# A change to a kernel

A Trainium2 kernel in raw Bass. Each change is traced through the code before it is run; then its result is given, and at the end why.

## The inputs

From the reference program:

~~~python
D_MODEL = 1024
BATCH = 1
SEQ = 1024
DEPTH = 1
RET_HEADS = 4
RET_HEAD_DIM = 128
RET_WIDTH = RET_HEADS * RET_HEAD_DIM
RET_CHUNK = 128
SWA_Q_HEADS = 8
SWA_KV_HEADS = 2
SWA_HEAD_DIM = 64
SWA_WIDTH = SWA_Q_HEADS * SWA_HEAD_DIM
SWA_KV_WIDTH = SWA_KV_HEADS * SWA_HEAD_DIM
WINDOW = 128
MIX_WIDTH = RET_WIDTH + SWA_WIDTH
IN_COLS = 4 * RET_WIDTH + SWA_WIDTH + 2 * SWA_KV_WIDTH
ROPE_THETA = 10000.0
PEER_HEADS = 8
PEER_N_KEYS = 128
PEER_N_EXPERTS = PEER_N_KEYS * PEER_N_KEYS
PEER_QUERY_DIM = 256
PEER_HALF = PEER_QUERY_DIM // 2
PEER_TOPK = 16
PEER_TOKEN_BLOCK = 128
LN_EPS = 1e-5
GN_EPS = 1e-6
ALPHA = (2.0 * DEPTH) ** 0.25
BETA = (8.0 * DEPTH) ** -0.25
NEG_INF = -1e30
kernel_name = "hymba_retnet_swa_peer_deepnorm"
_drawn_inputs = setup_inputs
def setup_inputs(seed: int = 0) -> dict:
    key = jax.random.key(seed)
    ks = jax.random.split(key, 13)
    f32 = jnp.float32
    col_scale = jnp.concatenate([
        jnp.ones((2 * RET_WIDTH,), f32),
        jnp.full((RET_WIDTH,), BETA, f32),
        jnp.ones((RET_WIDTH,), f32),
        jnp.ones((SWA_WIDTH + SWA_KV_WIDTH,), f32),
        jnp.full((SWA_KV_WIDTH,), BETA, f32),
    ])
    x = jax.random.normal(ks[0], (BATCH, SEQ, D_MODEL), f32)
    w_in = jax.random.normal(ks[1], (DEPTH, D_MODEL, IN_COLS), f32) * (D_MODEL ** -0.5) * col_scale
    ret_gn_w = 1.0 + 0.02 * jax.random.normal(ks[2], (DEPTH, RET_WIDTH), f32)
    swa_sinks = 0.5 * jax.random.normal(ks[3], (DEPTH, SWA_Q_HEADS), f32)
    w_out = jax.random.normal(ks[4], (DEPTH, MIX_WIDTH, D_MODEL), f32) * (MIX_WIDTH ** -0.5) * BETA
    ln1_w = 1.0 + 0.02 * jax.random.normal(ks[5], (DEPTH, D_MODEL), f32)
    ln1_b = 0.02 * jax.random.normal(ks[6], (DEPTH, D_MODEL), f32)
    w_pq = jax.random.normal(ks[7], (DEPTH, D_MODEL, PEER_HEADS * PEER_QUERY_DIM), f32) * (D_MODEL ** -0.5)
    peer_sub_keys = jax.random.normal(ks[8], (DEPTH, PEER_HEADS, 2, PEER_N_KEYS, PEER_HALF), f32) * (PEER_HALF ** -0.5)
    peer_u = jax.random.normal(ks[9], (DEPTH, PEER_N_EXPERTS, D_MODEL), f32) * (D_MODEL ** -0.5) * BETA
    peer_v = jax.random.normal(ks[10], (DEPTH, PEER_N_EXPERTS, D_MODEL), f32) * BETA
    ln2_w = 1.0 + 0.02 * jax.random.normal(ks[11], (DEPTH, D_MODEL), f32)
    ln2_b = 0.02 * jax.random.normal(ks[12], (DEPTH, D_MODEL), f32)
    return {"x": x, "w_in": w_in, "ret_gn_w": ret_gn_w, "swa_sinks": swa_sinks, "w_out": w_out,
            "ln1_w": ln1_w, "ln1_b": ln1_b, "w_pq": w_pq, "peer_sub_keys": peer_sub_keys,
            "peer_u": peer_u, "peer_v": peer_v, "ln2_w": ln2_w, "ln2_b": ln2_b}
def setup_inputs(seed=0):
    import zlib
    import numpy as np
    out = dict(_drawn_inputs(seed))
    spreads = {}
    factors = {'ret_gn_w': 5.7, 'swa_sinks': 8.0, 'ln2_w': 2.829, 'ln2_b': 2.887}
    for name, (base, spread) in spreads.items():
        noise = np.random.default_rng([zlib.crc32(name.encode()), seed]).standard_normal(out[name].shape)
        drawn = base * np.exp(spread * noise) if base else spread * noise
        out[name] = __import__('jax').numpy.asarray(drawn.astype(out[name].dtype))
    for name, factor in factors.items():
        out[name] = (out[name] * factor).astype(out[name].dtype)
    return out
~~~

## The kernel

This version passes the check below. Parts that the changes do not touch are left out, as marked.

~~~python
from contextlib import ExitStack
import numpy as np
import concourse.bass as bass
from concourse import mybir
F32 = mybir.dt.float32
F32R = mybir.dt.float32r
U32 = mybir.dt.uint32
ACT = mybir.ActivationFunctionType
ALU = mybir.AluOpType
AX = mybir.AxisListType
P = 128
D = 1024
T = 1024
KT = D // P
TB = T // P
RH, RD = 4, 128
RW = RH * RD
QH, KVH, SD = 8, 2, 64
G = QH // KVH
SW, SKV = QH * SD, KVH * SD
COLS = 4 * RW + SW + 2 * SKV
ALPHA = 2.0 ** 0.25
LN_EPS, GN_EPS = 1e-5, 1e-6
PH, NK, TOPK = 8, 128, 16
PAIRS = 2 * PH
NEG = -1e30
LOWEST = -3.0e38
GROUP = 4
GT = 32
NG = NK // GROUP
GB = 2
DB = TB - GB
DT = DB * P
UB = 3
ZB = TB - UB
ZT = ZB * P
def bc(ap, axis, n):
    v = ap.unsqueeze(axis)
    shape = list(v.shape)
    shape[axis] = n
    return v.to_broadcast(shape)
def wait(eng, sem, value):
    if not isinstance(value, int) or value > 0:
        eng.wait_ge(sem, value)
def turns(eng, n, turn, last=1):
    turn(0)
    with eng.Fori(1, n - last) as i:
        turn(i)
    for i in range(n - last, n):
        turn(i)
class Chain:
    def __init__(self, eng, sem):
        self.eng, self.sem, self.n = eng, sem, 0
    def link(self, ins):
        self.n += 1
        ins.then_inc(self.sem, 1)
        self.eng.wait_ge(self.sem, self.n)
    def restart(self):
        self.eng.wait_ge(self.sem, self.n)
        self.eng.sem_clear(self.sem)
        self.n = 0
def memory(nc, ctx):
    def sb(name, shape, dt=F32):
        return ctx.enter_context(nc.sbuf_tensor(name, shape, dt))
    def bank(name):
        return ctx.enter_context(nc.psum_tensor(name, [P, 512], F32))
    def sem(name):
        return ctx.enter_context(nc.semaphore(name))
    return sb, bank, sem
def project(nc, d):
    chunks = [("rot", 0, 512), ("rot", 512, 512), ("copy", 1024, 512), ("silu", 1536, 512),
              ("rot64", 2048, 512), ("kv", 2560, 256)]
    NB = 4
    OUT = 3
    with ExitStack() as ctx:
        sb, bank, sem = memory(nc, ctx)
        x_raw = sb("x_raw", [P, KT, T])
        x_hi = sb("x_hi", [P, KT, T], F32R)
        x_lo = sb("x_lo", [P, KT, T], F32R)
        w_raw = sb("w_raw", [P, KT, 512])
        w_hi = sb("w_hi", [P, 2, KT, 512], F32R)
        w_lo = sb("w_lo", [P, 2, KT, 512], F32R)
        rope = sb("rope", [P, TB, 2, RD // 2])
        rope64 = sb("rope64", [P, TB, 2, SD // 2])
        t_cos = sb("t_cos", [P, 512])
        t_sin = sb("t_sin", [P, 512])
        res = sb("res", [P, OUT, 512])
        ps = [bank(f"pp{i}") for i in range(NB)]
        x_here = [sem(f"x_here{k}") for k in range(KT)]
        w_here = [sem(f"w_here{k}") for k in range(KT)]
        rope_here = sem("rope_here")
        x_his, x_los = sem("x_his"), sem("x_los")
        w_his, w_los = sem("w_his"), sem("w_los")
        tile_done = sem("tile_done")
        res_act, res_dve = sem("res_act"), sem("res_dve")
        stored = [sem(f"stored{i}") for i in range(OUT)]
        own = sem("own_dve1")
        spent = [*x_here, *w_here, rope_here, x_his, x_los, w_his, w_los, tile_done, res_act, res_dve, *stored, own]
        tiles = [(c, tb) for c in range(len(chunks)) for tb in range(TB)]
        by_act = [chunks[c][0] in ("copy", "silu") for c, _ in tiles]
        def finished(n):
            return (res_act, sum(by_act[:n + 1])) if by_act[n] else (res_dve, n + 1 - sum(by_act[:n + 1]))
        with nc.Block() as block:
            @block.sync
            def _(sp):
                sp.dma_start(rope[:], d["rope"]).then_inc(rope_here, 16)
                sp.dma_start(rope64[:], d["rope64"]).then_inc(rope_here, 16)
                for k in range(KT):
                    sp.dma_start(x_raw[:, k], d["xT"][:, k]).then_inc(x_here[k], 16)
                    sp.dma_start(w_raw[:, k], d["w_in"][:, k, 0:512]).then_inc(w_here[k], 16)
                for n, (c, tb) in enumerate(tiles):
                    if tb == 0 and c + 1 < len(chunks):
                        _, c0, w = chunks[c + 1]
                        for k in range(KT):
                            sp.wait_ge(w_los, c * KT + k + 1)
                            sp.dma_start(w_raw[:, k, 0:w], d["w_in"][:, k, c0:c0 + w]).then_inc(w_here[k], 16)
                    _, c0, w = chunks[c]
                    sp.wait_ge(*finished(n))
                    sp.dma_start(d["proj"][tb * P:(tb + 1) * P, c0:c0 + w],
                                 res[:, n % OUT, 0:w]).then_inc(stored[n % OUT], 16)
                for i in range(OUT):
                    sp.wait_ge(stored[i], 16 * len(range(i, len(tiles), OUT)))
            @block.tensor
            def _(pe):
                for n, (c, tb) in enumerate(tiles):
                    w = chunks[c][2]
# ... lines 127 to 143 left out
                def split_w(c, k):
                    w = chunks[c][2]
                    act.wait_ge(w_here[k], 16 * (c + 1))
                    if c >= 2:
                        act.wait_ge(tile_done, TB * (c - 1))
                    nc.scalar.activation(w_hi[:, c % 2, k, 0:w], w_raw[:, k, 0:w], ACT.Copy).then_inc(w_his, 1)
# ... lines 150 to 163 left out
            def _(pool):
                for c, (_, _, w) in enumerate(chunks):
                    for k in range(KT):
                        pool.wait_ge(w_his, c * KT + k + 1)
                        nc.gpsimd.tensor_tensor(w_lo[:, c % 2, k, 0:w], w_raw[:, k, 0:w],
                                                w_hi[:, c % 2, k, 0:w].bitcast(F32), ALU.subtract).then_inc(w_los, 1)
# ... lines 170 to 172 left out
                def rotate(src, out, cos, sin, heads, half):
                    n = heads * 2 * half
                    s4 = src.rearrange("p (h a f) -> p h a f", h=heads, a=2)
                    c4 = t_cos[:, 0:n].rearrange("p (h a f) -> p h a f", h=heads, a=2)
                    n4 = t_sin[:, 0:n].rearrange("p (h a f) -> p h a f", h=heads, a=2)
                    o4 = out.rearrange("p (h a f) -> p h a f", h=heads, a=2)
                    cosb = bc(bc(cos, 1, 2), 1, heads)
                    sinb = bc(bc(sin, 1, 2), 1, heads)
                    nc.vector.tensor_tensor(c4, s4, cosb, ALU.mult)
                    chain.link(nc.vector.tensor_tensor(n4, s4, sinb, ALU.mult))
                    chain.link(nc.vector.tensor_tensor(o4[:, :, 0], c4[:, :, 0], n4[:, :, 1], ALU.subtract))
                    return nc.vector.tensor_tensor(o4[:, :, 1], c4[:, :, 1], n4[:, :, 0], ALU.add)
# ... lines 185 to 209 left out
class Ahead:
    def __init__(self, nc, ctx):
# ... lines 212 to 218 left out
        self.rows = [self.carve(D)]
        self.picked = self.carve(UB, PH * TOPK).bitcast(U32)
        self.picked_g, self.z_rows = self.carve(UB, PH * TOPK), self.carve(UB, PH * TOPK)
        self.taken = 0
        self.wq_raw = [self.carve(KT, P) for _ in range(2)]
# ... lines 224 to 229 left out
    def carve(self, *shape):
        n = int(np.prod(shape))
        piece = self.room[:, self.taken:self.taken + n]
        self.taken += n
        names = "abc"[:len(shape)]
        return piece.rearrange(f"p ({' '.join(names)}) -> p {' '.join(names)}", **dict(zip(names, shape)))
def attend(nc, d, hT_hi, hT_lo, room, spent):
    with ExitStack() as ctx:
# ... lines 238 to 268 left out
        RQ, RK, SQ, SK = b[3], b[4], b[5], b[0]
        RS, Y, KV = b[4], b[5], b[4]
        PV, YT, MIX, HT = b[0], b[1:3], b[6:8], b[6:8]
# ... lines 272 to 290 left out
        def parts(i):
            return not (isinstance(i, int) and i == TB), not (isinstance(i, int) and i == 0)
        with nc.Block() as block:
            @block.sync
            def _(sp):
                proj = d["proj"].rearrange("(n p) c -> n p c", p=P)
                x = d["x"].rearrange("(n p) c -> n p c", p=P)
                def load_qk(i):
                    for c in (slice(0, 2 * RW), slice(4 * RW, COLS - SKV)):
                        sp.dma_start(pj[:, c], proj[i][:, c]).then_inc(qk_here, 16)
                def load_v(i):
                    for c in (slice(2 * RW, 4 * RW), slice(COLS - SKV, COLS)):
                        sp.dma_start(pj[:, c], proj[i][:, c]).then_inc(v_here, 16)
                def load_wo(k):
                    sp.dma_start(wo_raw[k % 4][:], d["w_out"][:, k]).then_inc(wo_here[k % 4], 16)
                def turn(i):
                    front, back = parts(i)
                    more = front and not (isinstance(i, int) and i == TB - 1)
                    if more:
                        sp.wait_ge(ret_s, i + 1)
# ... lines 311 to 345 left out
                def project_out(i, a):
                    c = slice(a * 512, (a + 1) * 512)
                    for k in range(KT):
                        nc.tensor.matmul(MIX[a][:], yT_hi[:, k], wo_hi[:, k, c], start=(k == 0), stop=False)
                        nc.tensor.matmul(MIX[a][:], yT_hi[:, k], wo_lo[:, k, c], start=False, stop=False)
                        last = nc.tensor.matmul(MIX[a][:], yT_lo[:, k], wo_hi[:, k, c],
                                                start=False, stop=(k == KT - 1))
                    last.then_inc(mixed, 1)
# ... lines 354 to 439 left out
                def split_wo(ks):
                    for k in ks:
                        act.wait_ge(wo_here[k % 4], 16 * (k // 4 + 1))
                        nc.scalar.activation(wo_hi[:, k], wo_raw[k % 4][:], ACT.Copy).then_inc(wo_his, 1)
# ... lines 444 to 476 left out
                def split_wo(ks):
                    for k in ks:
                        pool.wait_ge(wo_his, k + 1)
                        nc.gpsimd.tensor_tensor(wo_lo[:, k], wo_raw[k % 4][:], wo_hi[:, k].bitcast(F32),
                                                ALU.subtract).then_inc(wo_los, 1)
# ... lines 482 to 607 left out
class TopK:
    def __init__(self, nc, ctx, room):
        sb = memory(nc, ctx)[0]
        self.nc = nc
        self.places = sb("places", [P, TOPK])
        room.taken = room.AFTER_WQ
        self.s_cp = room.carve(2, 2, NK)
        self.s_left = room.carve(2, NK)
        self.cand, self.cand_left = room.carve(TOPK, TOPK), room.carve(TOPK * TOPK)
        self.pick = room.carve(2, 2 * TOPK, TOPK)
        assert room.taken <= room.LOADED
        self.top = sb("top", [P, 2, TOPK])
        self.ab = sb("ab", [P, 2, 2, TOPK], U32)
        self.top_i = sb("top_i", [P, 2, 2, PH, TOPK], U32)
        self.best, self.pos = sb("best", [P, 2, PH, TOPK]), sb("pos", [P, 2, PH, TOPK], U32)
        self.gap, self.gap_e = sb("gap", [P, 2, PH, TOPK]), sb("gap_e", [P, 2, PH, TOPK])
        self.gap_sum, self.gap_r = sb("gap_sum", [P, PH]), sb("gap_r", [P, PH])
        self.found = sb("found", [P, 2, 3, PH, TOPK])
    def top16(self, link, values, left, out, index):
        nc = self.nc
        link(nc.vector.max(out[:, 0:8], values))
        nc.vector.max_index(index[:, 0:8], out[:, 0:8], values)
        link(nc.vector.match_replace(left, out[:, 0:8], values, LOWEST))
        link(nc.vector.max(out[:, 8:16], left))
        link(nc.vector.max_index(index[:, 8:16], out[:, 8:16], left))
    def side(self, link, p, b, h, scores):
        self.top16(link, scores, self.s_left[:, p], self.top[:, p], self.top_i[:, b % 2, p, h])
    def pairs(self, link, b, h):
        nc = self.nc
        link(nc.vector.tensor_tensor(self.cand[:], bc(self.top[:, 0], 2, TOPK), bc(self.top[:, 1], 1, TOPK), ALU.add))
        self.top16(link, self.cand[:].rearrange("p a b -> p (a b)"), self.cand_left[:],
                   self.best[:, b % 2, h], self.pos[:, b % 2, h])
    def gaps(self, b):
        best = self.best[:, b % 2]
        return self.nc.vector.tensor_tensor(self.gap[:, b % 2], best, bc(best[:, :, 0], 2, TOPK), ALU.subtract)
    def names(self, link, b, two):
        nc = self.nc
# ... lines 645 to 647 left out
        link(nc.vector.tensor_scalar(self.ab[:, 1], pos, 15, None, ALU.bitwise_and))
        link(nc.vector.tensor_tensor(self.pick[:], bc(self.ab[:].rearrange("p a h k -> p a (h k)"), 3, TOPK),
                                     bc(bc(self.places[:], 1, 2 * TOPK), 1, 2), ALU.is_equal))
        for a in range(2):
            pick = self.pick[:, a].rearrange("p (h k) c -> p h k c", k=TOPK)
            last = nc.vector.tensor_tensor(pick, pick, bc(self.top_i[:, b % 2, a, hs], 2, TOPK), ALU.mult)
        link(last)
        link(nc.vector.tensor_reduce(self.found[:, b % 2, 0:2, hs, :].rearrange("p a h k -> p a (h k)"),
                                     self.pick[:], AX.X, ALU.add))
    def exp(self, b):
        return self.nc.scalar.activation(self.gap_e[:, b % 2], self.gap[:, b % 2], ACT.Exp)
    def gates(self, link, b):
        nc = self.nc
        link(nc.vector.tensor_reduce(self.gap_sum[:], self.gap_e[:, b % 2], AX.X, ALU.add))
        link(nc.vector.reciprocal(self.gap_r[:], self.gap_sum[:]))
        link(nc.vector.tensor_tensor(self.found[:, b % 2, 2], self.gap_e[:, b % 2], bc(self.gap_r[:], 2, TOPK), ALU.mult))
class ExpertTiles:
    def __init__(self, nc, ctx):
        sb, _, sem = memory(nc, ctx)
        self.ident, self.iota = sb("ident4", [P, P]), sb("iota", [P, P])
        self.u_raw = [sb(f"u_raw{e}", [P, KT, P]) for e in range(2)]
        self.u_hi = [sb(f"u_hi{e}", [P, KT, P], F32R) for e in range(2)]
        self.u_lo = [sb(f"u_lo{e}", [P, KT, P], F32R) for e in range(2)]
        self.const_here = sem("const4")
        self.u_here = [sem(f"u_here{e}") for e in range(2)]
        self.u_hi_in = [sem(f"u_hi_in{e}") for e in range(2)]
        self.u_lo_in = [sem(f"u_lo_in{e}") for e in range(2)]
        self.nc = nc
    def hi(self, e):
        self.nc.scalar.activation(self.u_hi[e][:], self.u_raw[e][:], ACT.Copy).then_inc(self.u_hi_in[e], 1)
    def lo(self, e):
        self.nc.gpsimd.tensor_tensor(self.u_lo[e][:], self.u_raw[e][:], self.u_hi[e][:].bitcast(F32),
                                     ALU.subtract).then_inc(self.u_lo_in[e], 1)
def score(nc, d, hT_hi, hT_lo, tk, tiles, ahead):
    HT = T // 2
    with ExitStack() as ctx:
# ... lines 684 to 699 left out
        with nc.Block() as block:
            @block.sync
            def _(sp):
                def load(h):
                    for p in range(2):
                        wait(sp, w_los, 2 * h - 1 + p)
                        sp.dma_start(w_raw[p], d["w_pq"][2 * h + p]).then_inc(w_here[p], 16)
                sp.dma_start(keysT[:], d["keysT"]).then_inc(keys_here, 16)
                sp.dma_start(tk.places[:], d["iota"][:, 0:TOPK]).then_inc(places_here, 16)
                with sp.Fori(1, PH) as h:
                    load(h)
# ... lines 711 to 715 left out
            def _(pe):
                def query(h, p, a):
                    if a == 0:
                        pe.wait_ge(w_los, 2 * h + p + 1)
                    c = slice(a * HT, (a + 1) * HT)
                    for k in range(KT):
                        nc.tensor.matmul(q_ps[p][a][:], w_hi[p][:, k], hT_hi[:, k, c], start=(k == 0), stop=False)
                        nc.tensor.matmul(q_ps[p][a][:], w_hi[p][:, k], hT_lo[:, k, c], start=False, stop=False)
                        last = nc.tensor.matmul(q_ps[p][a][:], w_lo[p][:, k], hT_hi[:, k, c],
                                                start=False, stop=(k == KT - 1))
                    last.then_inc(q_done, 1)
                def scores(h, p):
                    for a in range(2):
                        pe.wait_ge(q_act, 4 * h + 2 * p + a + 1)
                        wait(pe, s_act, 4 * h)
                        for n in range(4):
                            tb = 4 * a + n
                            last = nc.tensor.matmul(s_ps[p][a][:, n * P:(n + 1) * P], qT[p][:, tb * P:(tb + 1) * P],
                                                    keysT[:, bass.ds(2 * h + p, 1), :].rearrange("p a k -> p (a k)"),
                                                    start=True, stop=True)
                        last.then_inc(s_done, 1)
                def turn(h):
                    query(h, 0, 0)
                    query(h, 0, 1)
                    query(h, 1, 0)
                    if isinstance(h, int) and h == 0:
                        pe.wait_ge(keys_here, 16)
                    scores(h, 0)
                    query(h, 1, 1)
                    scores(h, 1)
                turns(pe, PH, turn)
            @block.scalar
            def _(act):
                def split_w(h, p):
                    act.wait_ge(w_here[p], 16 * h + 16)
                    wait(act, q_done, 4 * h - 2 + 2 * p)
                    nc.scalar.activation(w_hi[p][:], w_raw[p], ACT.Copy).then_inc(w_his, 1)
                def query(h, p, a):
                    act.wait_ge(q_done, 4 * h + 2 * p + a + 1)
                    nc.scalar.activation(qT[p][:, a * HT:(a + 1) * HT], q_ps[p][a][:], ACT.Copy).then_inc(q_act, 1)
                def scores(h, p, a):
                    act.wait_ge(s_done, 4 * h + 2 * p + a + 1)
                    wait(act, s_stored, 16 * h)
                    wait(act, s_taken, h)
                    nc.scalar.activation(s_out[:, 4 * a:4 * a + 4, p], s_ps[p][a][:].rearrange("p (t k) -> p t k", k=NK),
                                         ACT.Copy).then_inc(s_act, 1)
                def turn(h):
                    last = isinstance(h, int) and h == PH - 1
                    query(h, 0, 0)
                    query(h, 0, 1)
                    if not last:
                        split_w(h + 1, 0)
                    query(h, 1, 0)
                    for a in range(2):
                        scores(h, 0, a)
                    query(h, 1, 1)
                    if not last:
                        split_w(h + 1, 1)
                    else:
                        act.wait_ge(tiles.u_here[0], 16)
                        tiles.hi(0)
                    for a in range(2):
                        scores(h, 1, a)
                    act.wait_ge(s_act, 4 * h + 4)
                    act.dma_start(d["scores"].rearrange("n h p k -> h p n k")[h][:, 2:TB],
                                  s_out[:, 2:TB].rearrange("p t a k -> p t (a k)")).then_inc(s_stored, 16)
                for p in range(2):
                    split_w(0, p)
                turns(act, PH, turn, last=2)
                act.wait_ge(s_stored, 16 * PH)
            @block.gpsimd
            def _(pool):
                pool.wait_ge(tiles.u_hi_in[0], 1)
                tiles.lo(0)
            @block.vector
            def _(v):
                chain = Chain(v, own)
                link = chain.link
                def split_w(h, p):
                    v.wait_ge(w_his, 2 * h + p + 1)
                    nc.vector.tensor_tensor(w_lo[p][:], w_raw[p], w_hi[p][:].bitcast(F32),
                                            ALU.subtract).then_inc(w_los, 1)
                def search(h, b):
                    for p in range(2):
                        tk.side(link, p, b, h, tk.s_cp[:, b, p])
                    tk.pairs(link, b, h)
                    if h % 2:
                        tk.names(link, b, h // 2)
                def turn(h):
                    if h:
                        search(h - 1, 0)
                    if h < PH - 1:
                        split_w(h + 1, 0)
                    if h:
                        search(h - 1, 1)
                    if h < PH - 1:
                        split_w(h + 1, 1)
                    v.wait_ge(s_act, 4 * h + 4)
                    link(nc.vector.tensor_scalar(tk.s_cp[:].rearrange("p b a k -> p b (a k)"),
                                                 s_out[:, 0:2].rearrange("p b a k -> p b (a k)"), 1.0, None, ALU.mult))
                    nc.vector.engine_nop().then_inc(s_taken, 1)
                    chain.restart()
                for p in range(2):
                    split_w(0, p)
                v.wait_ge(places_here, 16)
                for h in range(PH):
                    turn(h)
def experts_in(nc, d, hT_hi, hT_lo, tk, tiles, ahead):
    CUT = ZT - 2 * P
    Q = PH // 2
    RING, EARLY = 3, 2
    SLOTS = 32
    PER_TURN = [24, 46, 36, 36, 36, 36, 84, 86]
    GATE_SLOTS = [SLOTS - 2] * (DB - 1) + [21]
    GATE_BLOCKS = list(range(UB, TB)) + list(range(GB, UB))
    DOT_BLOCKS = [0] + list(range(GB, UB)) + list(range(1, GB))
    FIRST = TB - DB
    PRODUCTS_AT = [28, 28, 29, 29, 30, 31][:ZB]
    with ExitStack() as ctx:
        sb, bank, sem = memory(nc, ctx)
        ident, iota = tiles.ident, tiles.iota
        u_raw, u_hi, u_lo = tiles.u_raw, tiles.u_hi, tiles.u_lo
        z_sb = [sb(f"z_sb{e}", [P, ZT]) for e in range(2)]
        s_in = [sb(f"s_in{j}", [P, 2, NK]) for j in range(2)]
        iT, gT = sb("iT", [P, 2, P]), sb("gT", [P, P])
        hot = [sb(f"hot{g}", [P, 2, 4, NK]) for g in range(2)]
        hot1_g = [sb(f"hot1_g{g}", [P, 4, NK]) for g in range(2)]
        g_sb = [sb(f"g_sb{b}", [P, NK, GT]) for b in range(2)]
        rows_in = ahead.rows + [sb(f"u_rows{i}", [P, D]) for i in range(RING - len(ahead.rows))]
        h_own = sb("h_own", [P, D])
        kept = sb("kept", [P, 3, PH * TOPK])
        z_first, z_rest = [bank(f"z_first{e}") for e in range(2)], bank("z_rest")
        z_ps = [[z_first[e][:, 0:CUT], z_rest[:, e * 2 * P:(e + 1) * 2 * P]] for e in range(2)]
        h_ps = ctx.enter_context(nc.psum_tensor("h_ps", [P, D], F32))
        g_ps = [ctx.enter_context(nc.psum_tensor(f"g_ps{g}", [P, 4, NK], F32)) for g in range(2)]
        near = ctx.enter_context(nc.psum_tensor("near", [P, 512], F32))
        iota_ps = near[:, 0:NK]
        const_here, u_here, u_hi_in, u_lo_in = tiles.const_here, tiles.u_here, tiles.u_hi_in, tiles.u_lo_in
        z_done = [sem(f"z_done{e}") for e in range(2)]
        z_read = [sem(f"z_read{e}") for e in range(2)]
        z_stored = [sem(f"z_stored{e}") for e in range(2)]
        s_here = [sem(f"s_here{j}") for j in range(2)]
        s_taken = [sem(f"s_taken{j}") for j in range(2)]
        gaps, exps = sem("gaps"), sem("exps4")
        found_in, found_T = sem("found_in"), sem("found_T")
        hot_in = [sem(f"hot_in{g}") for g in range(2)]
        hot_g_in = [sem(f"hot_g_in{g}") for g in range(2)]
        g_done = [sem(f"g_done{g}") for g in range(2)]
        g_read = [sem(f"g_read{g}") for g in range(2)]
        g_stored = [sem(f"g_stored{b}") for b in range(2)]
        picked_in, h_here, h_taken = sem("picked_in"), sem("h_own_here"), sem("h_own_taken")
        late_gelu = sem("late_gelu")
        row_here = [sem(f"u_row_here{i}") for i in range(RING)]
        row_used = sem("u_row_used")
        own = sem("own_dve4")
        def own_rows(s, k):
            first = 6 if s == 0 else 0
            before, n = sum(PER_TURN[:s]), SLOTS - first
            return range(before + PER_TURN[s] * max(k - first, 0) // n, before + PER_TURN[s] * max(k + 1 - first, 0) // n)
        def steps_at(s, k):
            if s < FIRST or k < 1:
                return range(0)
            n, first = GATE_SLOTS[s - FIRST], SLOTS * (s - FIRST)
            k = min(k - 1, n)
            return range(first + SLOTS * k // n, first + SLOTS * min(k + 1, n) // n)
        def chunk(gm):
            return Q * (GATE_BLOCKS[gm // Q] - GB) + gm % Q
        LAST = GATE_BLOCKS[-1] - GB
        last_chunks = slice(Q * LAST, Q * LAST + Q)
        other_chunks = slice(0, Q * LAST) if LAST else slice(Q, Q * DB)
        with nc.Block() as block:
            @block.sync
            def _(sp):
                scores = d["scores"].rearrange("n h p k -> (n h) p k")
                gates = d["gates"].rearrange("c e i t -> e c (i t)")
                sp.dma_start(h_own[:], d["h"][DOT_BLOCKS[0]]).then_inc(h_here, 16)
                moved = 1
                for m in range(Q * TB):
                    for j in range(2):
                        if m < Q * (TB - 2):
                            wait(sp, s_taken[j], m)
                            sp.dma_start(s_in[j][:], scores[2 * m + j + 2 * PH].rearrange(
                                "p (a k) -> p a k", a=2)).then_inc(s_here[j], 16)
                        for e in range(2):
                            if 2 * m + j:
                                sp.wait_ge(u_lo_in[e], 2 * m + j)
                                sp.dma_start(u_raw[e][:], d["uT"][4 * m + 2 * j + e]).then_inc(u_here[e], 16)
                    if moved < UB and own_rows(m // Q, m % Q * 8).start > PH * TOPK * (moved - 1):
                        sp.wait_ge(h_taken, moved)
                        sp.dma_start(h_own[:], d["h"][DOT_BLOCKS[moved]]).then_inc(h_here, 16)
                        moved += 1
                    n = m - Q * (TB - 1)
                    if n == 0:
                        sp.wait_ge(found_in, TB - 2)
                        for e in range(2):
                            sp.wait_ge(z_stored[e], 16 * 2)
                        sp.dma_start(ahead.z_in[:], d["z"].rearrange("n e t -> e n t")[:, 0:GROUP]).then_inc(ahead.z_here, 16)
                    elif n == 1:
                        for b in range(2):
                            sp.wait_ge(g_stored[b], 16 * Q * (DB - 1) // 2)
                        sp.dma_start(ahead.g_in[:, other_chunks], gates[:, other_chunks, 0:GROUP * GT]
                                     ).then_inc(ahead.g_here, 16)
                    elif n == 2:
                        for e in range(2):
                            sp.dma_start(ahead.v_raw[e][:], d["v"][e]).then_inc(ahead.v_here[e], 16)
                    elif n == 3:
                        for b in range(2):
                            sp.wait_ge(g_stored[b], 16 * Q * DB // 2)
# ... lines 924 to 926 left out
            def _(pe):
# ... lines 928 to 942 left out
                def gates(step):
                    g = step % 2
                    pe.wait_ge(hot_g_in[g], step // 2 + 1)
                    wait(pe, g_read[g], step // 2)
                    for t in range(4):
                        last = nc.tensor.matmul(g_ps[g][:, t], hot[g][:, 1, t], hot1_g[g][:, t], start=True, stop=True)
                    last.then_inc(g_done[g], 1)
                for s in range(TB):
                    for k in range(SLOTS):
                        z_half(s * SLOTS // 2 + k // 2, k % 2)
                        for step in steps_at(s, k - 1):
                            gates(step)
                        if k == 0 and s >= FIRST:
                            b = GATE_BLOCKS[s - FIRST]
                            pe.wait_ge(found_in, b - 1 if b >= UB else TB - 1)
# ... lines 958 to 963 left out
            def _(act):
                def split_u(tile):
                    e, i = tile % 2, tile // 2
                    act.wait_ge(u_here[e], 16 * (i + 1))
                    wait(act, z_done[e], 2 * i)
                    tiles.hi(e)
                def scale_hot(step):
                    g, t0 = step % 2, 4 * (step % SLOTS)
                    act.wait_ge(hot_in[g], step // 2 + 1)
                    for t in range(4):
                        last = nc.scalar.activation(hot1_g[g][:, t], hot[g][:, 0, t], ACT.Copy,
                                                    scale=gT[:, t0 + t:t0 + t + 1])
                    last.then_inc(hot_g_in[g], 1)
# ... lines 977 to 988 left out
                for s in range(TB):
                    for k in range(SLOTS):
                        tile, a = s * SLOTS // 2 + k // 2, k % 2
                        e, i = tile % 2, tile // 2
                        if a == 0 and tile < NK - 1:
                            split_u(tile + 1)
                        act.wait_ge(z_done[e], 2 * i + a + 1)
# ... lines 996 to 999 left out
                        if a == 1:
                            act.wait_ge(z_read[e], 2 * i + 2)
                            act.dma_start(d["z"][tile], z_sb[e][:]).then_inc(z_stored[e], 16)
                        if s == 0 and k in (1, 3):
                            act.wait_ge(gaps, k // 2 + 1)
                            tk.exp(k // 2).then_inc(exps, 1)
                        if s < TB - 2 and k == SLOTS - 2:
                            act.wait_ge(gaps, s + 3)
                            tk.exp(s + 2).then_inc(exps, 1)
                        if UB > GB and s == TB - 2 and k == SLOTS - 6:
                            act.wait_ge(row_used, 2 * PH * TOPK)
                            nc.scalar.activation(kept[:, 2], ahead.z_rows[:, GB], ACT.Gelu).then_inc(late_gelu, 1)
                        for step in steps_at(s, k):
                            scale_hot(step)
                        for step in steps_at(s, k - 1):
                            take_gates(step)
                        if s == TB - 1 and 24 <= k < 24 + ZB:
                            c = slice((k - 24) * P, (k - 23) * P)
                            act.wait_ge(ahead.z_here, 16)
# ... lines 1019 to 1024 left out
            def _(pool):
                def split_u(tile):
                    e, i = tile % 2, tile // 2
                    pool.wait_ge(u_hi_in[e], i + 1)
                    tiles.lo(e)
                def gather(i):
                    b, slot, r = DOT_BLOCKS[i // (PH * TOPK)], i % (PH * TOPK), i % RING
                    if slot == 0:
                        pool.wait_ge(picked_in, b + 1)
                    wait(pool, row_used, i - RING + 1)
                    nc.gpsimd.indirect_dma_start(
                        out=rows_in[r][:], out_offset=None, in_=d["u"],
                        in_offset=bass.IndirectOffsetOnAxis(ap=ahead.picked[:, b, slot:slot + 1], axis=0)
                    ).then_inc(row_here[r], 16)
                for s in range(TB):
                    for k in range(SLOTS):
                        tile = s * SLOTS // 2 + k // 2
                        if k % 2 == 0 and tile < NK - 1:
                            split_u(tile + 1)
                        if s == 0 and k == 4:
                            for i in range(EARLY):
                                gather(i)
                        for i in own_rows(s, k):
                            if i + EARLY < UB * PH * TOPK:
                                gather(i + EARLY)
            @block.vector
            def _(v):
# ... lines 1052 to 1055 left out
                def keep_picked(b):
                    found = tk.found[:, b % 2].rearrange("p a h k -> p a (h k)")
                    nc.vector.tensor_copy(ahead.picked_g[:, b], found[:, 2])
                    if b >= GB:
                        nc.vector.tensor_copy(kept[:, 0:2], found[:, 0:2])
                    link(nc.vector.scalar_tensor_tensor(ahead.picked[:, b], found[:, 0], float(NK), found[:, 1],
                                                        ALU.mult, ALU.add))
                    nc.vector.engine_nop().then_inc(picked_in, 1)
                def top_piece(s, q, n):
# ... lines 1065 to 1077 left out
                    elif n == 6:
                        tk.names(link, b, q)
                    elif n == 7 and q == Q - 1:
                        v.wait_ge(exps, b + 1)
                        tk.gates(link, b)
                def make_hot(step):
                    g, t0 = step % 2, 4 * (step % SLOTS)
                    wait(v, g_done[g], step // 2)
                    nc.vector.tensor_tensor(hot[g][:], bc(bc(iota_ps, 1, 4), 1, 2), bc(iT[:, :, t0:t0 + 4], 3, NK),
                                            ALU.is_equal).then_inc(hot_in[g], 1)
                def dot(i):
                    b, slot, r = DOT_BLOCKS[i // (PH * TOPK)], i % (PH * TOPK), i % RING
                    v.wait_ge(row_here[r], 16 * (i // RING + 1))
                    wait(v, row_used, i)
                    if slot == 0:
                        v.wait_ge(h_here, 16 * (i // (PH * TOPK) + 1))
                        link(nc.vector.tensor_copy(h_ps[:], h_own[:]))
                        nc.vector.engine_nop().then_inc(h_taken, 1)
                    nc.vector.tensor_tensor_reduce(rows_in[r][:], rows_in[r][:], h_ps[:], 1.0, 0.0, ALU.mult, ALU.add,
                                                   ahead.z_rows[:, b, slot:slot + 1]).then_inc(row_used, 1)
                def first_product(t):
                    c = slice(t * P, (t + 1) * P)
                    v.wait_ge(ahead.g_here, 32)
                    v.wait_ge(ahead.gelu_in, t + 1)
                    zs = ahead.z_in[:, :, c].rearrange("p i (c t) -> p i c t", t=GT)
                    gs = ahead.g_in[:, Q * (t + UB - GB):Q * (t + UB - GB) + Q].rearrange("p c (i t) -> p i c t", t=GT)
                    nc.vector.tensor_tensor(zs, zs, gs, ALU.mult).then_inc(ahead.prod_in, 1)
                for b in range(2):
# ... lines 1106 to 1114 left out
                for s in range(TB):
                    for k in range(SLOTS):
                        if k == 1 and s >= FIRST:
                            v.wait_ge(found_T, s - FIRST + 1)
                            nc.vector.tensor_copy(iT[:], g_ps[0][:, 0:2])
# ... lines 1120 to 1124 left out
                        for i in own_rows(s, k):
                            dot(i)
                        if UB > GB and s == TB - 2 and k == SLOTS - 2:
                            v.wait_ge(late_gelu, 1)
                            link(nc.vector.tensor_tensor(kept[:, 2], kept[:, 2], ahead.picked_g[:, GB], ALU.mult))
                            nc.vector.engine_nop().then_inc(found_in, 1)
                        if s == TB - 1:
# ... lines 1132 to 1140 left out
def experts_out(nc, d, ahead):
    RING, EARLY = 4, 3
    ROWS = GB * PH * TOPK
    with ExitStack() as ctx:
# ... lines 1145 to 1152 left out
        rows_in = ahead.rows + [sb(f"v_rows{i}", [P, D]) for i in range(RING - len(ahead.rows))]
        a_rows = sb("a_rows", [P, GB, PH * TOPK])
        st, mv = sb("st5", [P, 2, 6]), sb("mv5", [P, TB, 2])
        var, rstd, minus_half = sb("var5", [P, TB]), sb("rstd5", [P, TB]), sb("minus_half5", [P, 1])
# ... lines 1157 to 1167 left out
        row_here = [sem(f"v_row_here{i}") for i in range(RING)]
        added = [sem(f"added{b}") for b in range(GB)]
        var_in, rstd_in, y_in, stored = (
            sem("var_in"), sem("rstd_in"), sem("y_in"), sem("stored5"))
        own, own_pool = sem("own_dve5"), sem("own_pool5")
        BANKS = 2 * DB
        SKIP = UB - GB
        def tokens(s):
            return slice(s * P, (s + 1) * P)
        def z_cols(s):
            return slice((s - SKIP) * P, (s - SKIP + 1) * P)
        def gate_view(r, s):
            return g_in[r % 2][:, 4 * s:4 * s + 4].rearrange("p c (i t) -> p i c t", t=GT)
        def z_view(r, s):
            return z_in[r % 2][:, :, z_cols(s)].rearrange("p i (c t) -> p i c t", t=GT)
        def a_view(a, s):
            return a[:, :, tokens(s)].rearrange("p i (c t) -> p i c t", t=GT)
        def rows_of(r):
            return range(ROWS * max(r - 1, 0) // (NG - 2), ROWS * r // (NG - 2)) if r < NG - 1 else range(0)
        def spread(r, s):
            mine = rows_of(r)
            return mine[len(mine) * s // DB:len(mine) * (s + 1) // DB]
        finish_order = list(range(GB)) + list(range(GB, TB))
        with nc.Block() as block:
            @block.sync
            def _(sp):
                def load_z(r):
                    p = r % 2
                    sp.dma_start(z_in[p][:], d["z"].rearrange("(r i) e t -> r e i t", i=GROUP)[r]).then_inc(z_here[p], 16)
                    sp.dma_start(g_in[p][:], d["gates"].rearrange("c e (r i) t -> r e c (i t)", i=GROUP)[r]).then_inc(
                        z_here[p], 16)
                def load_v(r, first=0):
                    for i in range(first, GROUP):
                        wait(sp, v_lo_in[i % 2], 2 * r + i // 2)
                        sp.dma_start(v_raw[i % 2][:], d["v"][GROUP * r + i]).then_inc(v_here[i % 2], 16)
# ... lines 1203 to 1207 left out
                sp.dma_start(ln[:, 1], d["ln2_b"]).then_inc(ln_here, 16)
                for r in range(2, NG):
                    sp.wait_ge(a_lo_in, DB * (r - 1))
                    load_z(r)
# ... lines 1212 to 1217 left out
            def _(pe):
                def turn(r, s, a, part):
# ... lines 1220 to 1222 left out
                    for i in part:
                        if s == 0 and a == 0:
                            pe.wait_ge(v_lo_in[i % 2], 2 * r + i // 2 + 1)
                        ah, al = a_hi[:, i, tokens(s)], a_lo[:, i, tokens(s)]
# ... lines 1227 to 1231 left out
                for part in (range(GROUP // 2), range(GROUP // 2, GROUP)):
                    for s in range(4):
                        if part[0] == 0:
                            pe.wait_ge(a_lo_in, s + 1)
                        for a in range(2):
                            turn(0, s, a, part)
                for r in range(NG):
                    for s in range(0 if r else 4, DB):
                        pe.wait_ge(a_lo_in, DB * r + s + 1)
# ... lines 1241 to 1244 left out
            def _(act):
                def hi(r, s):
                    if s >= SKIP:
                        act.wait_ge(prod_in, ZB * r + s - SKIP + 1)
                    elif r == 0:
                        act.wait_ge(ahead.g_here, 32)
                    wait(act, y_done, BANKS * (r - 1) + 2 * s + 2)
                    nc.scalar.activation(a_view(a_hi, s), (z_view if s >= SKIP else gate_view)(r, s), ACT.Copy
                                         ).then_inc(a_hi_in, 1)
                def split_v(r, i):
                    act.wait_ge(v_here[i % 2], 16 * (2 * r + i // 2 + 1))
                    nc.scalar.activation(v_hi[r % 2][:, i], v_raw[i % 2][:], ACT.Copy).then_inc(v_hi_in[i % 2], 1)
# ... lines 1257 to 1263 left out
                hi(0, DB - 1)
                nc.scalar.activation(a_rows[:], ahead.z_rows[:, 0:GB], ACT.Gelu).then_inc(rows_gelu, 1)
                for r in range(1, NG):
                    p = r % 2
                    act.wait_ge(z_here[p], 32 * ((r + 1) // 2))
# ... lines 1269 to 1274 left out
                            split_v(r, s)
                        if s:
                            hi(r, s - 1)
                    hi(r, DB - 1)
            @block.gpsimd
            def _(pool):
                def gather(i):
                    b, slot = i % GB, i // GB
                    if i >= RING:
                        was = i - RING
                        pool.wait_ge(added[was % GB], was // GB + 1)
                    nc.gpsimd.indirect_dma_start(
                        out=rows_in[i % RING][:], out_offset=None, in_=d["v"].rearrange("a b c -> (a b) c"),
                        in_offset=bass.IndirectOffsetOnAxis(ap=ahead.picked[:, b, slot:slot + 1], axis=0)
                    ).then_inc(row_here[i % RING], 16)
                nc.gpsimd.memset(minus_half[:], -0.5).then_inc(own_pool, 1)
                for r in range(NG):
                    mine = rows_of(r)
                    if r == 0:
                        for k in range(EARLY):
                            gather(k)
                    for k in mine:
                        if k + EARLY < ROWS:
                            gather(k + EARLY)
                pool.wait_ge(own_pool, 1)
                for n, s in enumerate(finish_order):
                    pool.wait_ge(var_in, n + 1)
                    nc.gpsimd.tensor_tensor(rstd[:, s:s + 1], var[:, s:s + 1], minus_half[:], ALU.pow
                                            ).then_inc(rstd_in, 1)
            @block.vector
            def _(v):
                chain = Chain(v, own)
                link = chain.link
                def finish(s):
                    n = finish_order.index(s)
                    for a in range(2):
                        ins = nc.vector.bn_stats(st[:, a], y[:, s, a * 512:(a + 1) * 512])
                    link(ins)
                    link(nc.vector.bn_aggr(mv[:, s], st[:]))
                    nc.vector.tensor_scalar(var[:, s:s + 1], mv[:, s, 1:2], LN_EPS, None, ALU.add).then_inc(var_in, 1)
                    if n == 0:
                        v.wait_ge(ln_here, 32)
                    link(nc.vector.scalar_tensor_tensor(y[:, s], y[:, s], mv[:, s, 0:1], ln[:, 0],
                                                        ALU.subtract, ALU.mult))
                    v.wait_ge(rstd_in, n + 1)
                    nc.vector.scalar_tensor_tensor(y[:, s], y[:, s], rstd[:, s:s + 1], ln[:, 1],
                                                   ALU.mult, ALU.add).then_inc(y_in, 1)
                def add_row(i):
                    b, slot = i % GB, i // GB
                    v.wait_ge(row_here[i % RING], 16 * (i // RING + 1))
                    wait(v, added[b], slot)
                    nc.vector.scalar_tensor_tensor(y[:, b], rows_in[i % RING][:], a_rows[:, b, slot:slot + 1], y[:, b],
                                                   ALU.mult, ALU.add).then_inc(added[b], 1)
                def product(r, s):
                    v.wait_ge(gelu_in, ZB * r + s - SKIP + 1)
                    nc.vector.tensor_tensor(z_view(r, s), z_view(r, s), gate_view(r, s), ALU.mult).then_inc(prod_in, 1)
                def lo(r, s):
                    v.wait_ge(a_hi_in, DB * r + s + 1)
                    nc.vector.tensor_tensor(a_view(a_lo, s), (z_view if s >= SKIP else gate_view)(r, s),
                                            a_view(a_hi, s).bitcast(F32), ALU.subtract).then_inc(a_lo_in, 1)
                def add(r, s):
                    for a in range(2):
                        n = BANKS * r + 2 * s + a
                        c = slice(a * 512, (a + 1) * 512)
                        v.wait_ge(y_done, n + 1)
                        nc.vector.tensor_tensor(y[:, GB + s, c], y_ps[n % 8][:], y[:, GB + s, c], ALU.add).then_inc(
                            y_read, 1)
                def split_v(r, i):
                    v.wait_ge(v_hi_in[i % 2], 2 * r + i // 2 + 1)
                    nc.vector.tensor_tensor(v_lo[r % 2][:, i], v_raw[i % 2][:], v_hi[r % 2][:, i].bitcast(F32),
                                            ALU.subtract).then_inc(v_lo_in[i % 2], 1)
                split_v(0, 0)
                lo(0, 0)
                split_v(0, 1)
                for s in range(1, DB - 1):
                    lo(0, s)
                split_v(0, 2)
                split_v(0, 3)
                lo(0, DB - 1)
                v.wait_ge(rows_gelu, 1)
                link(nc.vector.tensor_tensor(a_rows[:], a_rows[:], ahead.picked_g[:, 0:GB], ALU.mult))
                v.wait_ge(h_here, 16)
                nc.vector.tensor_scalar(y[:], y[:], ALPHA, None, ALU.mult).then_inc(h_scaled, 1)
                v.wait_ge(h_scaled, 1)
                for r in range(1, NG):
                    for s in range(DB):
                        if s >= SKIP:
                            product(r, s)
                        add(r - 1, s)
                        if s < GROUP:
                            split_v(r, s)
                        if s:
                            lo(r, s - 1)
                        for i in spread(r, s):
                            add_row(i)
                        if r == NG - 1 and s % 2 and s // 2 < GB:
                            v.wait_ge(added[s // 2], PH * TOPK)
                            finish(s // 2)
                    lo(r, DB - 1)
                for s in range(DB):
                    add(NG - 1, s)
                    v.wait_ge(y_read, BANKS * (NG - 1) + 2 * s + 2)
                    finish(GB + s)
def build(nc, d):
    spent = project(nc, d)
    with ExitStack() as ctx:
        ahead = Ahead(nc, ctx)
        with ExitStack() as inner:
            hT_hi = inner.enter_context(nc.sbuf_tensor("hT_hi", [P, KT, T], F32R))
            hT_lo = inner.enter_context(nc.sbuf_tensor("hT_lo", [P, KT, T], F32R))
            attend(nc, d, hT_hi, hT_lo, ahead, spent)
            tk = TopK(nc, inner, ahead)
            tiles = ExpertTiles(nc, inner)
            score(nc, d, hT_hi, hT_lo, tk, tiles, ahead)
            experts_in(nc, d, hT_hi, hT_lo, tk, tiles, ahead)
        experts_out(nc, d, ahead)
def tables():
    f = np.float32
    pos = np.arange(T, dtype=f)
    def rope(dim):
        inv = f(1.0) / (f(10000.0) ** (np.arange(0, dim, 2, dtype=f) / f(dim)))
        ang = pos[:, None] * inv[None, :]
        both = np.stack([np.cos(ang), np.sin(ang)], axis=1).astype(f)
        return np.ascontiguousarray(both.reshape(TB, P, 2, dim // 2).transpose(1, 0, 2, 3))
    idx = np.arange(P)
    log_g = np.log(1.0 - 2.0 ** (-5.0 - np.arange(RH)))
    diff = idx[:, None] - idx[None, :]
    decay = np.where(diff[None] >= 0, np.exp(np.maximum(diff, 0)[None] * log_g[:, None, None]), 0.0)
    scale = RD ** -0.5
    q, k = np.arange(P)[:, None] + P, np.arange(2 * P)[None, :]
    seen = (q - k >= 0) & (q - k < P)
    return {
        "rope": rope(RD), "rope64": rope(SD),
        "decayT": np.ascontiguousarray(decay.transpose(2, 0, 1) * scale).astype(f),
        "zeta": (np.exp((P - 1.0 - idx)[:, None] * log_g[None]) * scale).astype(f),
        "xi": rows(np.exp((idx + 1.0)[None] * log_g[:, None]).astype(f)),
        "masks": np.stack([np.where(seen & (k >= P), 0.0, NEG), np.where(seen, 0.0, NEG)], axis=1).astype(f),
        "ident": np.eye(P, dtype=f),
        "iota": np.broadcast_to(np.arange(P, dtype=f), (P, P)).copy(),
    }
def rows(a):
    return np.ascontiguousarray(np.broadcast_to(a, (P,) + a.shape))
def kernel(x, w_in, ret_gn_w, swa_sinks, w_out, ln1_w, ln1_b, w_pq, peer_sub_keys,
           peer_u, peer_v, ln2_w, ln2_b):
    import concourse.bacc as bacc
    from concourse.bass_utils import run_bass_kernel_spmd
    a = {k: np.asarray(v) for k, v in dict(
        x=x, w_in=w_in, ret_gn_w=ret_gn_w, swa_sinks=swa_sinks, w_out=w_out, ln1_w=ln1_w, ln1_b=ln1_b,
        w_pq=w_pq, keys=peer_sub_keys, u=peer_u, v=peer_v, ln2_w=ln2_w, ln2_b=ln2_b).items()}
    assert a["x"].shape == (1, T, D) and a["w_in"].shape == (1, D, COLS)
    def slices(w):
        return np.ascontiguousarray(w.reshape(KT, P, -1).transpose(1, 0, 2))
    heads = [g * G + n for n in range(G) for g in range(KVH)]
    cols = np.concatenate([np.arange(4 * RW)] + [4 * RW + h * SD + np.arange(SD) for h in heads]
                          + [np.arange(4 * RW + SW, COLS)])
    arrays = {
        "x": a["x"][0],
        "xT": slices(a["x"][0].T),
        "w_in": slices(a["w_in"][0][:, cols]),
        "w_out": slices(a["w_out"][0]),
        "w_pq": np.ascontiguousarray(a["w_pq"][0].reshape(KT, P, PAIRS, P).transpose(2, 1, 0, 3)),
        "keysT": np.ascontiguousarray(a["keys"][0].reshape(PAIRS, NK, P).transpose(2, 0, 1)),
        "uT": np.ascontiguousarray(a["u"][0].reshape(NK, NK, KT, P).transpose(0, 3, 2, 1)),
        "u": a["u"][0],
        "v": a["v"][0].reshape(NK, NK, D),
        "gn_w": rows(a["ret_gn_w"][0]), "sinks": rows(a["swa_sinks"][0]),
        "ln1_w": rows(a["ln1_w"][0]), "ln1_b": rows(a["ln1_b"][0]),
        "ln2_w": rows(a["ln2_w"][0]), "ln2_b": rows(a["ln2_b"][0]),
        **tables(),
    }
    nc = bacc.Bacc("TRN2", target_bir_lowering=False, num_devices=1)
    d = {n: nc.dram_tensor(f"in_{n}", t.shape, F32, kind="ExternalInput").ap() for n, t in arrays.items()}
    for n, shape in (("proj", (T, COLS)), ("h", (TB, P, D)), ("scores", (TB, PH, P, 2 * NK)),
                     ("z", (NK, P, ZT)), ("gates", (DT // GT, P, NK, GT))):
        d[n] = nc.dram_tensor(n, shape, F32, kind="Internal").ap()
    d["out"] = nc.dram_tensor("out", (T, D), F32, kind="ExternalOutput").ap()
    build(nc, d)
    r = run_bass_kernel_spmd(nc, [{f"in_{n}": t for n, t in arrays.items()}], core_ids=[0])
    return r.results[0]["out"].reshape(1, T, D)
~~~

## The check

Each version is built for the chip and then run in the instruction-level simulator with its race detector on. The run must end, and the outputs must be finite and agree with the reference within bounds. A version can fail by a data race, a semaphore race, a deadlock, NaN or inf, wrong values, a read of memory that it has not written, or a refusal by the build. The simulator fills memory that was never written with NaN and refuses most reads of bytes that still belong to an earlier tile.

## Change 1, to the kernel above

~~~diff
--- before.py
+++ after.py
@@ -28,7 +28,7 @@
 GROUP = 4
 GT = 32
 NG = NK // GROUP
-GB = 2
+GB = 3
 DB = TB - GB
 DT = DB * P
 UB = 3
@@ -825,7 +825,7 @@
     Q = PH // 2
     RING, EARLY = 3, 2
     SLOTS = 32
-    PER_TURN = [24, 46, 36, 36, 36, 36, 84, 86]
+    PER_TURN = [24, 46, 56, 38, 38, 38, 72, 72]
     GATE_SLOTS = [SLOTS - 2] * (DB - 1) + [21]
     GATE_BLOCKS = list(range(UB, TB)) + list(range(GB, UB))
     DOT_BLOCKS = [0] + list(range(GB, UB)) + list(range(1, GB))
~~~

### Trace

1. The diff, in order.
 - `GB = 2` becomes `GB = 3`. `DB` goes 6 to 5 and `DT` 768 to 640, while `UB`, `ZB` stay 3 and 5. It touches `gates`, `GATE_BLOCKS`, `DOT_BLOCKS`, `FIRST`, `kept`, `g_in`, `a_rows`, `added`, `BANKS`, `SKIP` and `finish_order`.
 - `PER_TURN` is redistributed over the eight turns of `experts_in`. It touches `row_here`, `row_used` and the `rows_in` ring.

2. `PER_TURN`: 24+46+56+38+38+38+72+72 = 384 = 3·128, so `own_rows` covers every dot. The running totals are 24, 70, 126, 164, 202, 240, 312, 384. `DOT_BLOCKS` is [0, 1, 2]. `gather(128)` falls in turn 3 and needs `picked_in` 2; `gather(256)` falls in turn 6 and needs 3. Turn 0 visibly issues the exponential of block 2, so its picks are due long before turn 6, although the call of `keep_picked` is in lines left out.

3. Gates: `GATE_BLOCKS` = [3, 4, 5, 6, 7], `FIRST` = 3, `GATE_SLOTS` has 5 entries. Could block 5's search overwrite `found[:, 1]` before block 3 is transposed? Turn 3 has PE working at k = 0 and Vector waiting `found_T` ≥ 1 at k = 1. `names` runs at piece 6. If pieces follow k (`top_piece` is partly left out), that wait closes the suspicion.

4. Does dropping the late block starve `found_in`? With `UB > GB` false, neither the late gelu nor its increment is emitted. PE waits `b - 1`, at most 6, and sync waits `TB - 2` = 6; the value 7 is only for `b < UB`, which no longer occurs. Both sides drop together.

5. Gate stores: `LAST` = 4, `other_chunks` = 0:16, last chunks 16:20. The waits are 16·4·4//2 = 128 and 160 per buffer, that is 8 and 10 stores each, matching 16 and 20 chunks. `first_product` reads `g_in` chunks 4t..4t+3 for t = 0..4, ending at 20. In bounds, if `g_in` follows `DB`; its carve is left out.

6. `experts_out`, matmul side: `BANKS` = 10, `SKIP` = 0. The opening covers s = 0..3 in eight banks; s = 4 reuses banks 0 and 1 after `add(0, 0)`, which Vector performs at r = 1, s = 0 once `product(1, 0)` is done. `hi` now always waits `prod_in`, and five first products supply r = 0. `split_v` needs s = 0..3, inside `range(5)`. No cycle appears in the printed lines.

7. Rows: `ROWS` = 384. `rows_of(30)` ends at 384 and `rows_of(31)` is empty. `gather(i)` waits on `added[(i-4) % 3]` at `(i-4)//3 + 1`; for i = 4 that is `added[0]` ≥ 1, given by `add_row(0)`. Last, i = 383 waits `added[1]` ≥ 127. Consistent.

8. Finishing: which blocks get a `finish` call? The gathered blocks come from `if r == NG - 1 and s % 2 and s // 2 < GB`. In `for s in range(DB)` s is 0..4, so s = 1 gives `finish(0)` and s = 3 gives `finish(1)`. Block 2 would need s = 5, which does not exist. The tail calls `finish(GB + s)`, blocks 3..7. Block 2 is never finished. With the old values s = 1 and 3 covered both gathered blocks.

9. What follows at run time? `finish_order` is [0, 1, ..., 7]. After `finish(0)` and `finish(1)`, `var_in` = 2 and `rstd_in` = 2. `finish(3)` has n = 3: it writes `var[:, 3]`, raises `var_in` to 3, then executes `v.wait_ge(rstd_in, n + 1)`, that is 4. Pool at n = 2 waits `var_in` ≥ 3, passes on block 3's increment, and computes `rstd[:, 2]` from `var[:, 2:3]`, which nobody wrote; `rstd_in` = 3. Pool at n = 3 then waits `var_in` ≥ 4.

10. Can anything free them? `var_in` is raised only in `finish`, and Vector stands inside `finish(3)`. `rstd_in` is raised only by Pool after its wait. Vector needs 4 and has 3; Pool needs 4 and has 3. The Trainium skill's hang-debugging page names unsatisfiable semaphore waits as a usual cause of a kernel-level hang.

11. Weighing: the stall of step 10 is certain on every schedule. Just before it Pool reads an unwritten `var` column; a complaint there would be a read of unwritten memory, but the bytes may hold stale finite data from earlier scopes. The forecast is a deadlock between Vector and Pool at the final normalization, with the stray read as the lesser possibility.

Verdict before the run: it deadlocks (chance of passing: 2 in 100).

### Result

The version read memory that it had not written, or went out of bounds.

~~~text
RuntimeError: Attempt to read data for sbuf tensor var5 (id: 105) accessed memory that's potentially conflicting with
  - g_sb1 (line 64, 
~~~

## Trying a fix

Steps 8 and 9 found it: `var5` is `var`, and its column 2 is never written when Pool reads it. `g_sb1` is an `experts_in` tensor, named in a message that is cut there. `GB = 3` needs three finishes within `DB` = 5 sub-turns; one per sub-turn supplies them in order.

~~~diff
--- before.py
+++ after.py
@@ -1368,7 +1368,7 @@
                         for i in spread(r, s):
                             add_row(i)
-                        if r == NG - 1 and s % 2 and s // 2 < GB:
-                            v.wait_ge(added[s // 2], PH * TOPK)
-                            finish(s // 2)
+                        if r == NG - 1 and s < GB:
+                            v.wait_ge(added[s], PH * TOPK)
+                            finish(s)
                     lo(r, DB - 1)
                 for s in range(DB):
~~~

At r = 31 the calls are `finish(0)`, `finish(1)` and `finish(2)`, followed by blocks 3 to 7, which is `finish_order`. Every `var` column is then written before Pool's matching wait passes. `rows_of(31)` is empty, so all 128 additions of each block are issued before these calls. No tensor grows. The remaining risk lies in the output stores, which are left out, and in the numbers, since the failed run compared none. Both probably follow `TB` and the counts already traced. Chance of passing: 88 in 100.

The patched version passed the check.

The run confirms that with three finishes at s = 0, 1 and 2 the kernel ends with values inside the bounds; the patched version was not run on a chip. The patch cures the fault and keeps both hunks of the change, giving up the free sub-turn between two finishes. The forecast's "Both probably follow `TB`" was a guess at left-out store lines. The `PER_TURN` hunk was not tested alone.

## Why change 1 failed

The deciding rule comes from the stated check: most reads of bytes that still belong to an earlier tile are refused, and Pool's read of `var` is one of them. Before the change, `GB` was 2 and `DB` was 6, so s = 1 and 3 covered both gathered blocks and every column of `var` was written before the increment that Pool counted.

The second fault is a mutual wait: two engines each wait for a count that only the other can raise. By the code a chip would be harmed too (not run): Vector would wait for `rstd_in` ≥ 4 while Pool waits for `var_in` ≥ 4, and block 2 would never be normalized.

The trace in hindsight. The cause was found in step 8, and step 9 even wrote that Pool "computes `rstd[:, 2]` from `var[:, 2:3]`, which nobody wrote". The ranking in step 11 went wrong: it called the read "the lesser possibility" because "the bytes may hold stale finite data from earlier scopes". That assumes only a NaN would betray the read. The check printed before the run says that the simulator refuses most reads of bytes that still belong to an earlier tile.

The order was also settled by the code. Pool must pass the `var_in` ≥ 3 wait and read column 2 before it can reach the `var_in` ≥ 4 wait on which it would stall. The read therefore precedes the deadlock on every schedule.

The patched version does not have the mutual wait of steps 9 and 10 either, since all eight blocks call `finish`.

To carry over. When a change raises a block count such as `GB`, list which blocks each guarded call in a loop such as `for s in range(DB)` reaches, since the change may shorten the loop as well. If one is skipped, check whether a consumer counting increments reads its unwritten column before any wait that would stall.
